# A change to a kernel

A Trainium2 kernel in Tile. Each change is traced through the code before it is run; then its result is given, and at the end why.

## The inputs

From the reference program:

~~~python
D_MODEL = 2048
BATCH = 1
SEQ = 256
DEPTH = 1
MEM_LEN = 256
CHUNK = 64
RET_HEADS = 4
RET_DK = 256
RET_DV = 256
GLA_HEADS = 4
GLA_DK = 128
GLA_DV = 256
GLA_LOWRANK = 16
GLA_TAU = 16.0
MIX_WIDTH = RET_HEADS * RET_DV + GLA_HEADS * GLA_DV
ROPE_BASE = 10000.0
MEM_HEADS = 4
MEM_HEAD_DIM = D_MODEL // MEM_HEADS
N_GROUPS = 4
EXPERTS_PER_GROUP = 8
N_EXPERTS = N_GROUPS * EXPERTS_PER_GROUP
EXPERT_FF = 512
FINE_TOP_K = 2
MOE_BLOCK = 128
LN_EPS = 1e-5
DEEPNORM_ALPHA = (2 * DEPTH) ** 0.25
DEEPNORM_BETA = (8 * DEPTH) ** -0.25
IN_SIZES = (RET_HEADS * RET_DK, RET_HEADS * RET_DK, RET_HEADS * RET_DV, RET_HEADS * RET_DV,
            GLA_HEADS * GLA_DK, GLA_HEADS * GLA_DK, GLA_HEADS * GLA_DV, GLA_HEADS * GLA_DV,
            GLA_LOWRANK)
IN_WIDTH = sum(IN_SIZES)
kernel_name = "hymba_retnet_gla_hmoe_deepnorm"
_drawn_inputs = setup_inputs
def setup_inputs(seed: int = 0) -> dict:
    key = jax.random.key(seed)
    ks = jax.random.split(key, 26)
    nrm = jax.random.normal
    L, D = DEPTH, D_MODEL
    offset = jax.random.randint(ks[2], (BATCH, 1), 0, 1024, dtype=jnp.int32)
    positions = offset + jnp.arange(SEQ, dtype=jnp.int32)[None, :]
    return {
        "x": nrm(ks[0], (BATCH, SEQ, D), jnp.float32),
        "mem": nrm(ks[1], (BATCH, MEM_LEN, D), jnp.float32),
        "positions": positions,
        "w_in": nrm(ks[3], (L, D, IN_WIDTH)) * D ** -0.5,
        "w_gla_a2": nrm(ks[4], (L, GLA_LOWRANK, GLA_HEADS * GLA_DK)) * GLA_LOWRANK ** -0.5,
        "b_gla_a": 0.1 * nrm(ks[5], (L, GLA_HEADS * GLA_DK)),
        "g_gla_norm": 1.0 + 0.02 * nrm(ks[6], (L, GLA_DV)),
        "w_mix_out": nrm(ks[7], (L, MIX_WIDTH, D)) * MIX_WIDTH ** -0.5 * DEEPNORM_BETA,
        "ln1_g": 1.0 + 0.02 * nrm(ks[8], (L, D)),
        "ln1_b": 0.02 * nrm(ks[9], (L, D)),
        "w_mq": nrm(ks[10], (L, D, D)) * D ** -0.5,
        "w_mk": nrm(ks[11], (L, D, D)) * D ** -0.5,
        "w_mv": nrm(ks[12], (L, D, D)) * D ** -0.5,
        "w_mo": nrm(ks[13], (L, D, D)) * D ** -0.5 * DEEPNORM_BETA,
        "ln2_g": 1.0 + 0.02 * nrm(ks[14], (L, D)),
        "ln2_b": 0.02 * nrm(ks[15], (L, D)),
        "w_route_group": nrm(ks[16], (L, D, N_GROUPS)) * D ** -0.5,
        "b_route_group": 0.01 * nrm(ks[17], (L, N_GROUPS)),
        "w_route_expert": nrm(ks[18], (L, D, N_EXPERTS)) * D ** -0.5,
        "b_route_expert": 0.01 * nrm(ks[19], (L, N_GROUPS, EXPERTS_PER_GROUP)),
        "w_exp_gate": nrm(ks[20], (L, N_EXPERTS, D, EXPERT_FF)) * D ** -0.5,
        "w_exp_up": nrm(ks[21], (L, N_EXPERTS, D, EXPERT_FF)) * D ** -0.5,
        "w_exp_down": nrm(ks[22], (L, N_EXPERTS, EXPERT_FF, D)) * EXPERT_FF ** -0.5 * DEEPNORM_BETA,
        "ln3_g": 1.0 + 0.02 * nrm(ks[23], (L, D)),
        "ln3_b": 0.02 * nrm(ks[24], (L, D)),
    }
def setup_inputs(seed=0):
    import zlib
    import numpy as np
    out = dict(_drawn_inputs(seed))
    spreads = {}
    factors = {'b_gla_a': 4.42,
     'g_gla_norm': 8.0,
     'b_route_group': 26.7,
     'b_route_expert': 13.577,
     'ln3_g': 8.314,
     'ln3_b': 8.186}
    for name, (base, spread) in spreads.items():
        noise = np.random.default_rng([zlib.crc32(name.encode()), seed]).standard_normal(out[name].shape)
        drawn = base * np.exp(spread * noise) if base else spread * noise
        out[name] = __import__('jax').numpy.asarray(drawn.astype(out[name].dtype))
    for name, factor in factors.items():
        out[name] = (out[name] * factor).astype(out[name].dtype)
    return out
~~~

## The kernel

This version passes the check below. Parts that the changes do not touch are left out, as marked.

~~~python
import math
from contextlib import ExitStack
import numpy as np
import concourse.bass as bass
import concourse.tile as tile
from concourse import mybir
from concourse.bass import ds
from concourse._compat import with_exitstack
F32 = mybir.dt.float32
F32R = mybir.dt.float32r
BF16 = mybir.dt.bfloat16
I32 = mybir.dt.int32
AF = mybir.ActivationFunctionType
OP = mybir.AluOpType
AX = mybir.AxisListType
PSUM = bass.MemoryType.PSUM
D = 2048
T = 256
EPS = 1e-5
ALPHA = 2.0 ** 0.25
NE = 32
# ... lines 22 to 37 stand in the diff
    return bass.AP(tensor=ap1d.tensor, offset=ap1d.offset + off, ap=[[0, parts], [1, n]])
@with_exitstack
def layer(ctx: ExitStack, tc: tile.TileContext, a, out):
# ... lines 41 to 53 stand in the diff
        return sm.tile(list(shape), dt, name=name, tag="s1", bufs=6)
    def s2(name, shape=(128, 2, T), dt=F32):
        return sm.tile(list(shape), dt, name=name, tag="s2", bufs=9)
    def acc_ps(shape=(128, 512)):
        return ps.tile(list(shape), F32, name="acc", tag="acc")
    def aux_ps(shape):
        return ps.tile(list(shape), F32, name="aux", tag="aux")
    mm = pe.matmul
    x2 = a["x"][0]
# ... lines 63 to 66 left out
    def dense_piece(w, c0, nk, ncol, k0):
        ap = a["w_dense"][len(pieces)].rearrange("p (k f) -> p k f", k=nk)
        specs.append((w, c0, nk, ncol, k0))
        def load():
            t = half([128, nk, ncol], name="wr")
            sp.dma_start(out=t, in_=ap)
            return t
        pieces.append((load, nk, ncol))
        return len(pieces) - 1
    def load_one():
        raws[st_["loaded"]] = pieces[st_["loaded"]][0]()
        st_["loaded"] += 1
    def pump():
# ... lines 80 to 87 stand in the diff
        xraws[i] = load()
        xs[kind] += n
        xs["loaded"] += 1
    def xpump(n=1000):
        while n and xs["loaded"] < len(xpieces):
            _, kind, c = xpieces[xs["loaded"]]
            if xs[kind] + c > lim[kind]:
# ... lines 95 to 97 left out
    def xtake(i):
        while xs["loaded"] <= i:
            xload_one()
        _, kind, n = xpieces[i]
        xs[kind] -= n
        t = xraws.pop(i)
        xpump()
        return t
    def ensure_split(n):
        while st_["split"] < min(n, len(pieces)):
            i = st_["split"]
            _, nk, ncol = pieces[i]
            while st_["loaded"] <= i:
                load_one()
            raw = raws.pop(i)
            hi = half([128, nk, ncol], F32R, name="wh")
            lo = half([128, nk, ncol], F32R, name="wl")
# ... lines 115 to 124 left out
    flags = set()
    def need(f):
        while f not in flags:
            yield False
    bgq2 = []
# ... lines 130 to 149 left out
    def l1_block(ids, xT, evac, nbg=1):
        accs = [acc_ps() for _ in range(2)]
        for q, i in enumerate(ids):
            hi, lo = get_split(i)
            for kc in range(2):
                K = 2 * q + kc
                xt = xT[K // 4][:, K % 4]
                for t in range(2):
                    xh, xl = xt[:, 0, t * 128:(t + 1) * 128], xt[:, 1, t * 128:(t + 1) * 128]
                    mm(accs[t], xh, hi[:, kc], start=(K == 0), stop=False)
                    mm(accs[t], xh, lo[:, kc], start=False, stop=False)
                    mm(accs[t], xl, hi[:, kc], start=False, stop=(K == 15))
            for _ in range(nbg):
                step()
        evac(accs)
    def l2_block(ids, xT, evac, nbg=1, pre=None):
        accs = [acc_ps() for _ in range(2)]
        for q, i in enumerate(ids):
            if pre is not None:
                pre(q)
            hi, lo = get_split(i)
# ... lines 171 to 185 left out
    def l2_sum(dst, acc, scale=None):
        t = s1("l2t")
        if scale is None:
            act.activation(t, acc[:, T:], AF.Copy)
            dve.tensor_tensor(dst, acc[:, :T], t, op=OP.add)
        else:
            act.activation(t, acc[:, T:], AF.Copy, scale=scale)
            dve.scalar_tensor_tensor(dst, acc[:, :T], scale, t, op0=OP.mult, op1=OP.add)
    def l1_ids(w, c0):
        return [dense_piece(w, c0, 2, 512, 2 * q) for q in range(8)]
# ... lines 196 to 202 stand in the diff
    causal = cB[:, 1792:2048]
    ustr = cp.tile([128, 128], BF16, name="ustr")
    pool.iota(ij, pattern=[[1, T]], base=0, channel_multiplier=-1, allow_small_or_imprecise_dtypes=True)
# ... lines 206 to 212 stand in the diff
    ones = cp.tile([128, 128], F32, name="ones")
    pool.memset(ones, 1.0)
# ... lines 215 to 218 left out
    ids = {}
# ... lines 220 to 251 left out
    def make_T(src, dst, affine=None):
        for q in range(8):
            p = aux_ps([128, 2, T])
            for k in range(2):
                kc = 2 * q + k
# ... lines 257 to 262 left out
            else:
                g, b = affine
                f = s2("fT")
                for k in range(2):
                    kc = 2 * q + k
                    act.activation(f[:, k], p[:, k], AF.Identity, scale=g[:, kc:kc + 1], bias=b[:, kc:kc + 1])
                act.activation(d[:, :, 0], f, AF.Copy)
# ... lines 270 to 276 stand in the diff
        dve.tensor_tensor(dst[:, :, 1], src, dst[:, :, 0].bitcast(F32), op=OP.subtract)
    xraw = []
    def load_x(q):
        t = half([128, 4, T], name="xr4")
        sp.dma_start(out=t, in_=a["x_T"][:, 4 * q:4 * q + 4])
        xraw.append(t)
    def first(q):
# ... lines 284 to 290 left out
                    split_x(xT[k][:, c:c + 2], xraw[k][:, c:c + 2])
                ensure_split(k + 1)
# ... lines 293 to 299 stand in the diff
    wa2 = cA[:, 1024:1536]
    bga = cA[:, 1536:2048]
    pool.memset(cA[:, 512:1536], 0.0)
# ... lines 303 to 311 left out
        sp.dma_start(out=wgl[:, :, :16], in_=a["w_gl"])
# ... lines 313 to 315 left out
        sp.dma_start(out=bga, in_=bcast_rows(a["b_gla_a"][0], 512))
        yield True
        sp.dma_start(out=pos_i, in_=bcast_rows(a["positions"][0], T))
        sp.dma_start(out=invf, in_=a["inv_freq"])
        sp.dma_start(out=gnb, in_=bcast_rows(a["g_gla_norm"][0], 256))
        flags.add("small")
        yield True
        sp.dma_start(out=ln2g, in_=a["ln2_g"].rearrange("l (p k) -> (l p) k", k=16))
        sp.dma_start(out=ln2b, in_=a["ln2_b"].rearrange("l (p k) -> (l p) k", k=16))
        yield True
        sp.dma_start(out=wr[:, :, 32:36], in_=a["w_route_group"][0].rearrange("(k p) f -> p k f", p=128))
        sp.dma_start(out=wr[:, :, 0:32], in_=a["w_route_expert"][0].rearrange("(k p) f -> p k f", p=128))
        yield True
        sp.dma_start(out=br[:, 32:36], in_=bcast_rows(a["b_route_group"][0], 4))
        sp.dma_start(out=br[:, 0:32], in_=bcast_rows(a["b_route_expert"][0].rearrange("g e -> (g e)"), 32))
# ... lines 331 to 333 left out
    def bg_consts():
# ... lines 335 to 374 left out
        for h in range(4):
            lg = float(np.log1p(-np.exp2(np.float32(-5.0 - h))).astype(np.float32))
            e = s1("dexp")
            act.activation(e, rel, AF.Exp, scale=lg)
            dve.scalar_tensor_tensor(Dm[:, h], e, 0.0625, causal, op0=OP.mult, op1=OP.mult)
# ... lines 380 to 386 stand in the diff
    rrs = cp.tile([128, 2, 8], F32, name="rrs")
    def bg_gla():
        yield from need("consts")
        pg = aux_ps([128, 512])
        for k in range(4):
            for j in range(4):
                K = 4 * j + k
                mm(pg[32 * j:32 * j + 32].rearrange("p (a b) -> p a b", a=2), wgl[:, K],
                   xT[K // 4][:, K % 4].bitcast(F32), start=(k == 0), stop=(k == 3))
        glr = s1("glr")
# ... lines 397 to 403 stand in the diff
            mm(pz, glr[:, t * 128:(t + 1) * 128], wa2, start=True, stop=True)
            dve.tensor_tensor(ex[:, t], pz, bga, op=OP.add)
# ... lines 406 to 409 left out
        act.activation(ex, ex, AF.Ln, bias=1.0)
        dve.tensor_tensor(la, la, ex, op=OP.subtract)
# ... lines 412 to 418 stand in the diff
            for k in range(2):
                h = 2 * hp + k
                mm(pb[:, k], la[:, 0, h * 128:(h + 1) * 128], causal, start=True, stop=False)
                mm(pb[:, k, 128:], la[:, 1, h * 128:(h + 1) * 128], causal[:, :128], start=False, stop=True)
            act.activation(gb[:, 2 * hp:2 * hp + 2], pb, AF.Copy)
# ... lines 424 to 432 stand in the diff
        Sc = s1("Sc", (128, 2, 4, 32))
        def scores(qs, ks, mi):
# ... lines 435 to 498 left out
        act.activation(S[2], p, AF.Copy)
# ... lines 500 to 506 stand in the diff
                for k in range(2):
                    h = 2 * hp + k
                    vs = slice(1024 + h * 256, 1024 + (h + 1) * 256)
                    if t == 0:
                        mm(po[:, k], S[0][:, h], vt[0][:, vs], start=True, stop=True)
                    else:
                        mm(po[:, k], S[2][:, h], vt[0][:, vs], start=True, stop=False)
# ... lines 514 to 605 left out
    bgq2.append(bg_small())
    bgq.append(bg_consts())
    bgq.append(bg_gla())
    for h in range(4):
        bgq.append(bg_ret(h))
    for h in range(2):
# ... lines 612 to 618 stand in the diff
    for b in range(2):
        l1_block(ids["rv", b], xT, ev_v(512 * b))
    for h in range(4):
        l2_block(ids["rk", h], xT, rotary(h, "k"))
        l2_block(ids["rq", h], xT, rotary(h, "q"))
# ... lines 624 to 630 stand in the diff
    def bg_memT():
        yield True
        yield True
        for q in range(8):
            split_x(memT[q // 2][:, 2 * (q % 2):2 * (q % 2) + 2], mtok[q // 4][:, 2 * (q % 4):2 * (q % 4) + 2])
            yield True
    bgq.append(bg_memT())
# ... lines 638 to 644 stand in the diff
        for i, n in enumerate(("ln1_g", "ln1_b", "ln2_g", "ln2_b")):
            sp.dma_start(out=lnr[16 * i:16 * i + 16], in_=a[n].rearrange("l (k p) -> (l k) p", p=128))
        yield True
        yield from make_T(rows(mixed), mT)
        pl = aux_ps([128, 64])
        pe.transpose(pl, lnr, ident[:64, :64])
        act.activation(lnT, pl, AF.Copy)
        yield True
    bgq.append(bg_mT())
    def ev_k(b):
        def evac(accs):
            for f in range(2):
                i = 2 * b + f
                l2_sum(kT[i // 8][:, i % 8], accs[f])
        return evac
# ... lines 660 to 666 stand in the diff
                act.activation(vm[t][:, 512 * b:512 * b + 512], accs[t], AF.Copy)
# ... lines 668 to 686 stand in the diff
    def ln_rstd(n=4):
# ... lines 688 to 692 left out
    def normalize(h):
        dve.scalar_tensor_tensor(nb1, lnmv[:, :, 0], -1.0, lnrs[:, :, 1], op0=OP.mult, op1=OP.mult)
# ... lines 695 to 703 stand in the diff
    def bg_h1T():
        yield True
        yield True
        yield from make_T(rows(h1), h1T, affine=(lnT[:, 0:16], lnT[:, 16:32]))
        flags.add("h1T")
# ... lines 709 to 721 left out
        for _ in range(5):
# ... lines 723 to 748 left out
    oT = {}
    ISC = 512.0 ** -0.5
    qTs = {}
    def ev_q(b):
        h, hf = divmod(b, 2)
        def evac(accs):
            if hf == 0:
                qTs[h] = [half([128, 4, T], F32R, name="qT") for _ in range(2)]
            for f in range(2):
                t = s1("qs")
                l2_sum(t, accs[f])
                hi, lo = (x[:, 2 * hf + f] for x in qTs[h])
                act.activation(hi, t, AF.Copy)
                dve.tensor_tensor(lo, t, hi.bitcast(F32), op=OP.subtract)
        return evac
    def bg_att(h):
        yield True
        yield from need(("k", h // 2))
        q = qTs[h]
        p = aux_ps([128, 2, T])
        for t in range(2):
            for f in range(4):
                i = 4 * h + f
                qh, ql = (x[:, f, t * 128:(t + 1) * 128] for x in q)
                kh, kl = (x[i // 8][:, i % 8] for x in (kH, kL))
# ... lines 774 to 788 left out
        pp = aux_ps([128, 2, T])
        for m in range(2):
            for t in range(2):
                pe.transpose(pp[:, m, t * 128:(t + 1) * 128], pr[:, t, m * 128:(m + 1) * 128], ident)
        pH, pL = s2("pH", dt=F32R), s2("pL", dt=F32R)
        act.activation(pH, pp, AF.Copy)
        dve.tensor_tensor(pL, pp, pH.bitcast(F32), op=OP.subtract)
# ... lines 796 to 802 stand in the diff
                i = 4 * h + 2 * fp + k
                for m in range(2):
                    vh, vl = (x[m][:, i * 128:(i + 1) * 128] for x in (vH, vL))
# ... lines 806 to 808 left out
            d = oT[h][:, 2 * fp:2 * fp + 2]
            act.activation(d[:, :, 0], po, AF.Copy)
            dve.tensor_tensor(d[:, :, 1], po, d[:, :, 0].bitcast(F32), op=OP.subtract)
# ... lines 812 to 818 stand in the diff
        for c in range(0, D, 512):
            x, xh, xl = (y[:, c:c + 512] for y in f)
            act.activation(xh, x, AF.Copy)
            pool.tensor_tensor(xl, x, xh.bitcast(F32), op=OP.subtract)
            yield True
    def bg_kv():
        for n in range(2):
            for _ in split_unit(kT[n], kH, kL, [128, 8, T], f"k{n}"):
                yield True
                if n:
                    yield True
            flags.add(("k", n))
            if n == 0:
                for t in range(2):
                    yield from split_unit(vm[t], vH, vL, [128, D], f"v{t}")
                flags.add("v")
    bgq2.append(bg_kv())
    bgq2.append(bg_affine(h1, a["ln1_g"][0], a["ln1_b"][0]))
    st_["ahead"] = 2
    for b in range(8):
        l2_block(ids["mq", b], h1T, ev_q(b))
        if b % 2:
            bgq.append(bg_att(b // 2))
    att = list(bgq)
    rt = ctx.enter_context(tc.tile_pool(name="rt", bufs=1))
    def r(shape, name):
        return rt.tile([128] + shape, F32, name=name)
# ... lines 846 to 854 left out
        sp.dma_start(out=lnrow[16 * i:16 * i + 16], in_=a[n].rearrange("l (k p) -> (l k) p", p=128))
# ... lines 856 to 884 left out
        dve.scalar_tensor_tensor(d, d, ALPHA, acc, op0=OP.mult, op1=OP.add)
    def mo_stats(t, c0, n):
        for c in range(c0, c0 + n, 256):
            dve.bn_stats(lnst[:, t, c // 256], h1[t][:, c:c + 256])
    par = []
    def bg_mo(c0, n, accs):
        for t in range(2):
            mo_evac(t, c0, n, accs[t])
            mo_stats(t, c0, n)
        yield True
# ... lines 895 to 915 stand in the diff
        def load():
            src = dn_rows(e)[:, k, c0:c0 + n]
            if kind == "s":
                ts = [s2("dn", (128, 512)) for _ in range(n // 512)]
# ... lines 920 to 960 stand in the diff
        step()
        for g in list(par):
            if next(g, None) is None:
# ... lines 964 to 970 stand in the diff
    def mo_piece(i, b, h, kp):
        hi, lo = get_split(i)
        for kc in range(2):
            xt = oT[h][:, 2 * kp + kc]
            K = 4 * h + 2 * kp + kc
            for t in range(2):
                xh, xl = xt[:, 0, t * 128:(t + 1) * 128], xt[:, 1, t * 128:(t + 1) * 128]
                mm(accs[b][t], xh, hi[:, kc], start=(K == 0), stop=False)
                mm(accs[b][t], xh, lo[:, kc], start=False, stop=False)
                mm(accs[b][t], xl, hi[:, kc], start=False, stop=(K == 15))
    for h in range(3):
        for kp in range(2):
            for b in range(3):
                mo_piece(ids["mo", h, b, kp], b, h, kp)
# ... lines 985 to 991 stand in the diff
            mo_piece(ids["mo", 3, b, kp], b, 3, kp)
            mo_step()
        par.append(bg_mo(512 * b, 512, accs[b]))
    pa = {b: [(aux_ps if b == 6 else acc_ps)([128, 256]) for _ in range(2)] for b in (6, 7)}
    for n, (b, q) in enumerate(MOQ):
        hi, lo = get_split(ids["mo", b][q])
        for kc in range(4):
            K = 4 * q + kc
            xt = oT[q][:, kc]
            for t in range(2):
                xh, xl = xt[:, 0, t * 128:(t + 1) * 128], xt[:, 1, t * 128:(t + 1) * 128]
# ... lines 1003 to 1011 stand in the diff
        if (b, q) == (6, 3):
            par.append(bg_mo(1536, 256, pa[6]))
# ... lines 1014 to 1020 stand in the diff
    h2 = h1
# ... lines 1022 to 1038 left out
    for _ in range(20):
# ... lines 1040 to 1063 left out
        dve.tensor_reduce(m, src, axis=AX.X, op=OP.max)
        dve.tensor_tensor(oh, src, bc(m[:, :, :, None], R5), op=OP.is_equal)
        dve.tensor_tensor(oh, oh, bc(desc[:, None, None, :], R5), op=OP.mult)
        dve.tensor_reduce(k, oh, axis=AX.X, op=OP.max)
# ... lines 1068 to 1082 left out
    for _ in range(4):
        mm(warm[:, :128], ident, ident, start=True, stop=True)
    rk1 = r([2, NE], "rk1")
    dve.scalar_tensor_tensor(rk1, prk, 1.0, A, op0=OP.add, op1=OP.mult)
    def onehot(dst, e0, n):
        dve.tensor_tensor(dst, bc(io1[:, None, None, :], [2, n, CAP]),
# ... lines 1089 to 1100 stand in the diff
        m = 4 if e0 else 2
        for q in range(16 // m):
            p = aux_ps([128, m, n * CAP])
# ... lines 1104 to 1106 left out
            for k in range(m):
                kc = m * q + k
# ... lines 1109 to 1115 left out
    for _ in range(3):
# ... lines 1117 to 1148 left out
        dve.tensor_reduce(cmx, pct, axis=AX.X, op=OP.max)
        dve.tensor_scalar(thr, thr, cmx, None, op0=OP.is_lt)
        dve.tensor_reduce(nov, thr, axis=AX.X, op=OP.add)
        dve.tensor_scalar(nit, nov, float(NE), None, op0=OP.mult)
        yield True
    def overflow():
        n = nc.values_load(nit[0:1, 0:1], min_val=0, max_val=8 * NE,
                           skip_runtime_bounds_check_because="a sum of eight comparisons times NE")
        with tc.If(n > 0):
            with tc.For_i(0, n, 1) as i:
# ... lines 1159 to 1180 left out
                for kc in range(16):
                    dve.tensor_scalar(ox[:, kc], px[:, kc], ln2g[:, kc:kc + 1], ln2b[:, kc:kc + 1],
                                      op0=OP.mult, op1=OP.add)
                pt = aux_ps([CAP, T])
                for t in range(2):
                    pe.transpose(pt[:, t * 128:(t + 1) * 128], oG[:, t], ident)
                oGT = s1("oGT", (CAP, T))
# ... lines 1188 to 1196 stand in the diff
                hh = sm.tile([128, 128], F32, name="ehh", tag="e", bufs=1)
                act.activation(hh, pgu[0], AF.Silu)
                dve.tensor_tensor(hh, pgu[1], hh, op=OP.mult)
                ph = aux_ps([128, 128])
                pe.transpose(ph, hh, ident)
                hht = sm.tile([128, 128], F32, name="eht", tag="et", bufs=1)
                act.activation(hht, ph, AF.Copy)
# ... lines 1204 to 1218 left out
    ov1 = r([CAP], "ov1")
    pool.iota(ov1, pattern=[[1, CAP]], base=1, channel_multiplier=0, allow_small_or_imprecise_dtypes=True)
    fo = []
    def row_bcast(i, c):
        p = aux_ps([128, 512])
        for k in range(4):
            r0 = 16 * i + 4 * c + k
# ... lines 1226 to 1232 stand in the diff
            for t in range(2):
                dve.scalar_tensor_tensor(fo[t][:, sl], h2[t][:, sl], ALPHA, g, op0=OP.mult, op1=OP.mult)
                dve.scalar_tensor_tensor(fo[t][:, sl], b, ALPHA, fo[t][:, sl], op0=OP.mult, op1=OP.add)
# ... lines 1236 to 1243 stand in the diff
        yield True
        odd = s1("odd", (6, 4))
        oi = odd[:, 0:1].bitcast(I32)
# ... lines 1247 to 1253 stand in the diff
        yield True
        for c in range(4):
            for i in range(2):
                act.activation(gb3[i][:, c * 512:c * 512 + 512], row_bcast(2 + i, c), AF.Copy)
            yield True
    ys, GT = {}, {}
# ... lines 1260 to 1287 left out
    LAST = NE - 1
    for e in range(NE):
        for x in batches[1:]:
            if x[0] == e + 2:
                bgq.append(gather(*x))
        while e not in xe:
# ... lines 1294 to 1303 stand in the diff
            overflow()
        if e == LAST - 2:
            bgq.append(bg_gb3())
        gu_ids, dn_ids = eids[e]
        pg = acc_ps([128, 256])
        if e == 1:
            bgq.append(bg_gates())
        for q in range(8):
# ... lines 1312 to 1322 stand in the diff
            if e or q > 3:
# ... lines 1324 to 1335 stand in the diff
        dve.tensor_tensor(hh, pg[:64], hh, op=OP.mult)
        step()
# ... lines 1338 to 1340 left out
        hht = sm.tile([128, 4, 32], F32, name="eht", tag="et", bufs=1)
        act.activation(hht.rearrange("p (a b) t -> p b a t", a=2), pt.rearrange("p b (a t) -> p b a t", a=2), AF.Copy)
# ... lines 1343 to 1345 left out
        py = acc_ps()
        n = 0
        for i in dn_ids:
            for w in xtake(i):
                k, j = divmod(n, 4)
# ... lines 1351 to 1357 stand in the diff
        if e % GB == GB - 1:
            bgq.append(combine(tuple(range(e - GB + 1, e + 1))))
        if e == LAST - 1:
            bgq.append(combine(tuple(range(LAST - LAST % GB, LAST))))
    drain()
    g3, b3, row3 = gb3
# ... lines 1364 to 1366 left out
    def down(i):
        c0, n = LASTC[i]
        py = acc_ps([128, n])
# ... lines 1370 to 1375 left out
    def finish(i):
        c0, n = LASTC[i]
# ... lines 1378 to 1407 left out
        sp.dma_start(out=out[0, t * 128:(t + 1) * 128, sl], in_=fo[t][:, sl])
# ... lines 1409 to 1417 left out
    for i, (t, c) in enumerate((t, c) for t in range(2) for c in range(3)):
        sl = slice(c * 512, (c + 1) * 512)
        p = acc_ps()
        mm(p, nbT[:, t * 128:(t + 1) * 128], row3[:, sl], start=True, stop=True)
        dve.scalar_tensor_tensor(fo[t][:, sl], fo[t][:, sl], lnrs[:, t, 1:2], p, op0=OP.mult, op1=OP.add)
        store(t, sl)
        if i == 1:
# ... lines 1425 to 1431 stand in the diff
    f = np.float32(10000.0) ** (-np.arange(half, dtype=np.float32) / np.float32(half))
    return {"inv_freq": f.astype(np.float32).reshape(128, 1)}
# ... lines 1434 to 1445 stand in the diff
    import concourse.bacc as bacc
    from concourse.bass_utils import run_bass_kernel_spmd
    nc = bacc.Bacc("TRN2", target_bir_lowering=False, num_devices=1, dynamic_dma_scratch_size=2048)
    arrays, aps = {}, {}
    inputs = {n: np.asarray(v) for n, v in inputs.items()}
    feed = {n: np.ascontiguousarray(inputs[n]) for n in _INS}
    feed.update(_consts())
# ... lines 1453 to 1460 left out
    for i, (w, c0, nk, n, k0) in enumerate(specs):
# ... lines 1462 to 1464 left out
~~~

## The check

Each version is built for the chip and then run in the instruction-level simulator with its race detector on. The run must end, and the outputs must be finite and agree with the reference within bounds. A version can fail by a data race, a semaphore race, a deadlock, NaN or inf, wrong values, a read of memory that it has not written, or a refusal by the build. The simulator fills memory that was never written with NaN and refuses most reads of bytes that still belong to an earlier tile. Tile gives a tile its slot at its first write; tiles of one tag take their slots in the order in which the code first writes them, while other ready work may be reordered; a deadlock over slots is found when the kernel is built. The race detector takes semaphore waits and drains, with what follows from them, as order. Queue order serves between TensorE's matmuls and transposes, except in the row-tile case below; on another engine it does not order a compute instruction's write after an earlier compute instruction's read, whatever the distance. It also counts as data races, when nothing orders them, two engines on one PSUM bank and 32-partition quadrant, reads included; two matmuls from different row tiles of one tiling mode into one bank and quadrant; and two Pool instructions in which different Q7 cores both read or both write the same 16 partitions, the cores being counted from each operand's start partition. A wait on an engine's compute instruction covers its earlier compute instructions. Most reads of SBUF or PSUM bytes last written under another tensor's name are refused, padding included.

## Change 1, to the kernel above

~~~diff
--- before.py
+++ after.py
@@ -22,16 +22,14 @@
 FF = 512
 CAP = 32
 FIRST = 32
-NU = 17
+NP = 8
+NQ = 3
 NH = 12
-NP = 3
-U1 = 9
-U2 = 7
-NSPLIT = 4
 ND = 272
 OVERFLOW = True
 MOQ = [(6, 0), (6, 1), (7, 0), (6, 2), (6, 3), (7, 1), (7, 2), (7, 3)]
 MOH = [4, 4, 4, 4, 5, 8, 10, 12]
+MOP = [5, 5, 5, 5, 5, 6, 6, 7]
 MOX = [0, 0, 1, 0, 0, 1, 9, 9]
 LASTC = [(0, 512), (512, 512), (1024, 512), (1536, 256), (1792, 256)]
 def bcast_rows(ap1d, n, off=0, parts=128):
@@ -41,13 +39,15 @@
     nc = tc.nc
     pe, act, dve, pool, sp = nc.tensor, nc.scalar, nc.vector, nc.gpsimd, nc.sync
     cp = ctx.enter_context(tc.tile_pool(name="cp", bufs=1))
-    up = ctx.enter_context(tc.tile_pool(name="up", bufs=NU))
+    pp = ctx.enter_context(tc.tile_pool(name="pp", bufs=NP))
     hp_ = tc.alloc_tile_pool(name="hp", bufs=NH, side="right")
     sm = ctx.enter_context(tc.tile_pool(name="sm", bufs=2))
     ps = ctx.enter_context(tc.tile_pool(name="ps", bufs=4, space=PSUM))
     ctx.enter_context(tc.manual_schedule())
-    def unit(shape, dt=F32, name="u"):
-        return up.tile(shape, dt, name=name, tag="u")
+    def pair(shape, dt=F32, name="p"):
+        return pp.tile(shape, dt, name=name, tag="p")
+    def single(shape, dt=F32, name="s8"):
+        return sm.tile(shape, dt, name=name, tag="s8", bufs=1)
     def half(shape, dt=F32, name="h"):
         return hp_.tile(shape, dt, name=name, tag="h")
     def s1(name, shape=(128, T), dt=F32):
@@ -80,8 +80,8 @@
         while st_["loaded"] < len(pieces) and st_["loaded"] - st_["split"] < st_["raw"]:
             load_one()
     xpieces, xraws = [], {}
-    xs = dict(loaded=0, u=0, h=0, s=0, p=0)
-    lim = dict(u=0, h=0, s=0, p=0)
+    xs = dict(loaded=0, h=0, s=0, p=0, q=0)
+    lim = dict(h=0, s=0, p=0, q=0)
     def xload_one():
         i = xs["loaded"]
         load, kind, n = xpieces[i]
@@ -196,7 +196,8 @@
     def l2_ids(w, c0):
         return [dense_piece(w, c0, 4, 256, 4 * q) for q in range(4)]
     ident = cp.tile([128, 128], F32, name="ident")
-    cB = unit([128, D], name="cB")
+    cBA = pair([128, 2, D], name="cBA")
+    cB, cA = cBA[:, 0], cBA[:, 1]
     sincos = cB[:, 0:512].rearrange("p (a b) -> p a b", a=2)
     Dm = cB[:, 512:1536].rearrange("p (h n) -> p h n", h=4)
     ij = cB[:, 1536:1792]
@@ -206,7 +207,7 @@
     dve.tensor_scalar(ident, ij[:, :128], 0.0, None, op0=OP.is_equal)
     dve.tensor_scalar(ustr, ij[:, :128], 0.0, None, op0=OP.is_gt)
     warm = aux_ps([128, 128])
-    for _ in range(6):
+    for _ in range(12):
         mm(warm, ident, ident, start=True, stop=True)
     eps_t = cp.tile([128, 1], F32, name="eps_t")
     pool.memset(eps_t, EPS)
@@ -270,7 +271,8 @@
                 dve.tensor_tensor(d[:, :, 1], f, d[:, :, 0].bitcast(F32), op=OP.subtract)
             yield True
     def split_T(name):
-        return [unit([128, 4, 2, T], F32R, name=f"{name}{i}") for i in range(4)]
+        ts = [pair([128, 2, 4, 2, T], F32R, name=f"{name}{i}") for i in range(2)]
+        return [t[:, i] for t in ts for i in range(2)]
     xT = split_T("xT")
     def split_x(dst, src):
         act.activation(dst[:, :, 0], src, AF.Copy)
@@ -293,7 +295,6 @@
         if q == 2:
             st_["raw"], st_["ahead"] = 2, 3
             pump()
-    cA = unit([128, D], name="cA")
     pos_i = cA[:, 0:T].bitcast(I32)
     gnb = cA[:, T:2 * T]
     wgl = cA[:, 512:1024].rearrange("p (k f) -> p k f", k=16)
@@ -380,7 +381,8 @@
             yield True
         flags.add("consts")
         yield True
-    gqk = unit([128, 2, 4, T], name="gqk")
+    gl0 = pair([128, 2, D], name="gqk")
+    gqk = gl0[:, 0].rearrange("p (a h t) -> p a h t", a=2, h=4)
     vt, mixed = [], []
     rstat = cp.tile([128, 2, 4, 2], F32, name="rstat")
     gss = cp.tile([128, 2, 4], F32, name="gss")
@@ -397,7 +399,7 @@
         l2_sum(glr, pg)
         yield True
         yield True
-        lx = unit([128, 2, 2, 512], name="lx")
+        lx = gl0[:, 1].rearrange("p (a t f) -> p a t f", a=2, t=2)
         la, ex = lx[:, 0], lx[:, 1]
         for t in range(2):
             pz = aux_ps([128, 512])
@@ -412,7 +414,8 @@
         yield True
         yield True
         yield True
-        gbE = unit([128, 2, 4, T], name="gbE")
+        gl1 = pair([128, 2, D], name="gbE")
+        gbE = gl1[:, 0].rearrange("p (a h t) -> p a h t", a=2, h=4)
         gb, E = gbE[:, 0], gbE[:, 1]
         for hp in range(2):
             pb = aux_ps([128, 2, T])
@@ -424,9 +427,10 @@
         yield True
         yield from need("gqk")
         gq, gk = gqk[:, 0], gqk[:, 1]
-        Sa = unit([128, 3, 4, 128], name="Sa")
+        Sa = gl1[:, 1, :1536].rearrange("p (c h n) -> p c h n", c=3, h=4)
         S = [Sa[:, c] for c in range(3)]
-        QK = [unit([128, 2, 4, T], name=f"QK{i}") for i in range(2)]
+        gl2 = pair([128, 2, 2, 4, T], name="QK")
+        QK = [gl2[:, i] for i in range(2)]
         QL = [t[:, 0] for t in QK]
         KL = [t[:, 1] for t in QK]
         levels = [1, 2, 4, 8, 16, 32, 64]
@@ -500,7 +504,8 @@
         yield True
         yield from need("gv")
         if not mixed:
-            mixed.extend(unit([128, D], name=f"mixed{t}") for t in range(2))
+            mx_ = pair([128, 2, D], name="mixed")
+            mixed.extend(mx_[:, t] for t in range(2))
         for hp in range(2):
             for t in range(2):
                 po = aux_ps([128, 2, 256])
@@ -612,7 +617,8 @@
         l2_block(ids["gq", h], xT, ev_gqk(0, h), nbg=h, pre=None if h else first)
         l2_block(ids["gk", h], xT, ev_gqk(1, h))
     flags.add("gqk")
-    vt.extend(unit([128, D], name=f"vt{t}") for t in range(2))
+    vt_ = pair([128, 2, D], name="vt")
+    vt.extend(vt_[:, t] for t in range(2))
     for b in range(2):
         l1_block(ids["gv", b], xT, ev_v(1024 + 512 * b))
     flags.add("gv")
@@ -624,7 +630,8 @@
         assert "gla" in flags
     for b in range(2):
         l1_block(ids["rg", b], xT, ev_gate(512 * b, False))
-    mtok = [unit([128, 8, T], name=f"mtok{t}") for t in range(2)]
+    mt_ = pair([128, 2, 8, T], name="mtok")
+    mtok = [mt_[:, t] for t in range(2)]
     for t in range(2):
         sp.dma_start(out=mtok[t], in_=a["mem_T"][:, 8 * t:8 * t + 8])
     memT = split_T("memT")
@@ -638,7 +645,8 @@
     for b in range(2):
         l1_block(ids["gg", b], xT, ev_gate(1024 + 512 * b, True))
     drain()
-    kT = [unit([128, 8, T], name=f"kT{i}") for i in range(2)]
+    kT_ = pair([128, 2, 8, T], name="kT")
+    kT = [kT_[:, i] for i in range(2)]
     mT = split_T("mT")
     def bg_mT():
         lnr = s1("lnr", (64, 128))
@@ -660,7 +668,8 @@
     for b in range(8):
         l2_block(ids["mk", b], memT, ev_k(b))
     drain()
-    vm = [unit([128, D], name=f"vm{t}") for t in range(2)]
+    vm_ = pair([128, 2, D], name="vm")
+    vm = [vm_[:, t] for t in range(2)]
     def ev_vm(b):
         def evac(accs):
             for t in range(2):
@@ -668,19 +677,18 @@
         return evac
     for b in range(3):
         l1_block(ids["mv", b], memT, ev_vm(b))
-    h1 = [unit([128, D], name=f"h1_{t}") for t in range(2)]
+    h1_ = pair([128, 2, D], name="h1")
+    h1 = [h1_[:, t] for t in range(2)]
     lnst = cp.tile([128, 2, 8, 6], F32, name="lnst")
     lnmv = cp.tile([128, 2, 2], F32, name="lnmv")
     lnrs = cp.tile([128, 2, 2], F32, name="lnrs")
-    def load_res(b):
-        xr = unit([128, 2, 1024], name="xr")
-        sp.dma_start(out=xr, in_=x2.rearrange("(t p) d -> p t d", p=128)[:, :, 1024 * b:1024 * b + 1024])
-        return xr
-    def ev_mix(b, xr):
+    xres = pair([128, 2, D], name="xr")
+    sp.dma_start(out=xres, in_=x2.rearrange("(t p) d -> p t d", p=128))
+    def ev_mix(b):
         def evac(accs):
             for t in range(2):
                 d = h1[t][:, 512 * b:512 * b + 512]
-                dve.scalar_tensor_tensor(d, xr[:, t, (b % 2) * 512:(b % 2) * 512 + 512], ALPHA, accs[t],
+                dve.scalar_tensor_tensor(d, xres[:, t, b * 512:b * 512 + 512], ALPHA, accs[t],
                                          op0=OP.mult, op1=OP.add)
                 dve.bn_stats(lnst[:, t, b], d)
         return evac
@@ -695,9 +703,7 @@
         act.activation(h[1], h[1], AF.Identity, scale=lnrs[:, 1, 1:2], bias=nb1[:, 1:2])
         dve.tensor_scalar(h[0], h[0], lnmv[:, 0, 0:1], lnrs[:, 0, 1:2], op0=OP.subtract, op1=OP.mult)
     for b in range(4):
-        if b % 2 == 0:
-            xr = load_res(b // 2)
-        l1_block(ids["mix", b], mT, ev_mix(b, xr))
+        l1_block(ids["mix", b], mT, ev_mix(b))
     ln_rstd()
     normalize(h1)
     h1T = split_T("h1T")
@@ -796,7 +802,9 @@
         yield True
         yield True
         yield from need("v")
-        oT[h] = unit([128, 4, 2, T], F32R, name="oT")
+        if h % 2 == 0:
+            o_ = pair([128, 2, 4, 2, T], F32R, name="oT")
+            oT[h], oT[h + 1] = o_[:, 0], o_[:, 1]
         for fp in range(2):
             po = aux_ps([128, 2, T])
             for k in range(2):
@@ -812,7 +820,8 @@
             yield True
     kH, kL, vH, vL = [], [], [], []
     def split_unit(src, his, los, shape, name):
-        hi, lo = (unit(shape, F32R, name=name + x) for x in "HL")
+        hl = pair([128, 2] + shape[1:], F32R, name=name)
+        hi, lo = hl[:, 0], hl[:, 1]
         his.append(hi)
         los.append(lo)
         f = [x.rearrange("p a b -> p (a b)") if len(shape) == 3 else x for x in (src, hi, lo)]
@@ -895,21 +904,26 @@
         if n == 512:
             yield True
         yield from bg_router(c0 // 128, n // 128)
-    wg, wu, wd = a["w_exp_gate"][0], a["w_exp_up"][0], a["w_exp_down"][0]
+    wd = a["w_exp_down"][0]
     eids = {}
     def xpiece(load, kind, n):
         xpieces.append((load, kind, n))
         return len(xpieces) - 1
-    def gu_piece(e, q, split=False):
+    wgu = a["w_gu"]
+    def gu_piece(e, q):
         def load():
-            src = (wg if q % 2 else wu)[e].rearrange("(p k) f -> p k f", k=16)
-            k0, n = 4 * (q // 2), 2 if split else 4
-            ts = [(half if split else unit)([128, n, FF], name="gu") for _ in range(4 // n)]
+            t = pair([128, 8, FF], name="gu")
+            sp.dma_start(out=t.rearrange("p k f -> p (k f)"), in_=wgu[e, q])
+            return [t[:, k] for k in range(8)]
+        return xpiece(load, "p", 1)
+    def gu_part(e, q, s):
+        def load():
+            ts = [half([128, 2, FF], name="gu") for _ in range(2)]
             for i, t in enumerate(ts):
-                sp.dma_start(out=t, in_=src[:, k0 + n * i:k0 + n * i + n])
-            return [t[:, k] for t in ts for k in range(n)]
-        return xpiece(load, *(("h", 2) if split else ("u", 1)))
-    pairs = []
+                c = 2048 * s + 1024 * i
+                sp.dma_start(out=t.rearrange("p k f -> p (k f)"), in_=wgu[e, q][:, c:c + 1024])
+            return [t[:, k] for t in ts for k in range(2)]
+        return xpiece(load, "h", 2)
     def dn_rows(e):
         return wd[e].rearrange("(p k) f -> p k f", k=4)
     def dn_piece(e, k, c0, n, kind):
@@ -920,41 +934,41 @@
                 for i, t in enumerate(ts):
                     sp.dma_start(out=t, in_=src[:, 512 * i:512 * i + 512])
                 return ts
-            t = (unit if kind == "u" else half)([128, n], name="dn")
+            t = half([128, n], name="dn")
             sp.dma_start(out=t, in_=src)
             return [t[:, c:c + 512] for c in range(0, n, 512)]
         return xpiece(load, kind, n // 512 if kind == "s" else 1)
-    def dn_pair(e, i):
+    qq = []
+    def dn_pair(e, i, kind="q"):
         def load():
-            t = pairs[0].tile([128, 2, D], F32, name="dp", tag="p")
+            t = pair([128, 2, D], name="dp") if kind == "p" else qq[0].tile([128, 2, D], F32, name="dp", tag="q")
             sp.dma_start(out=t, in_=dn_rows(e)[:, 2 * i:2 * i + 2])
             return [t[:, k, c:c + 512] for k in range(2) for c in range(0, D, 512)]
-        return xpiece(load, "p", 1)
+        return xpiece(load, kind, 1)
+    lastw = []
     def dn_cols(c0, n):
         def load():
-            t = unit([128, 4, n], name="dn")
-            sp.dma_start(out=t, in_=a["w_last"][:, 4 * c0:4 * c0 + 4 * n].rearrange("p (k f) -> p k f", k=4))
+            if c0 % 1024 == 0:
+                lastw.append(qq[0].tile([128, 4 * 1024], F32, name="dl", tag="q"))
+            c = c0 % 1024
+            t = lastw[-1][:, 4 * c:4 * c + 4 * n]
+            sp.dma_start(out=t, in_=a["w_last"][:, 4 * c0:4 * c0 + 4 * n])
+            t = t.rearrange("p (k f) -> p k f", k=4)
             return [t[:, k] for k in range(4)]
-        return xpiece(load, "u", 1)
-    early = []
-    for e in range(NE):
-        gu = [gu_piece(e, q, split=(e == 1 and q >= 8 - NSPLIT)) for q in range(len(early) if e == 1 else 0, 8)]
-        if e == NE - 1:
-            dn = [dn_cols(c0, n) for c0, n in LASTC]
-        elif e > 1:
-            dn = [dn_pair(e, i) for i in range(2)]
-        elif e:
-            gu = early + gu
-            dn = [dn_piece(e, 0, 0, D, "u"), dn_piece(e, 1, 0, 1024, "s"), dn_piece(e, 1, 1024, 1024, "s")]
-            dn += [dn_piece(e, k, 0, D, "u") for k in (2, 3)]
-        else:
-            dn = [dn_piece(e, 0, 0, D, "u")]
-            for n, (k, c) in enumerate((k, c) for k in range(1, 4) for c in range(2)):
-                if n == 5:
-                    early = [gu_piece(1, q) for q in range(2)]
-                dn.append(dn_piece(e, k, 1024 * c, 1024, "h" if n < 4 else "s"))
-        eids[e] = gu, dn
-    lim["u"] = NU - 10
+        return xpiece(load, "q", int(c0 % 1024 == 0))
+    g0 = [gu_piece(0, q) for q in range(4)]
+    d0 = [dn_piece(0, k, c, 1024, "h") for k in range(2) for c in (0, 1024)]
+    g1 = [gu_piece(1, 0)]
+    d0 += [dn_piece(0, k, c, 1024, "h") for k in range(2, 4) for c in (0, 1024)]
+    g1 += [gu_piece(1, 1)]
+    g13 = [gu_part(1, 3, s) for s in range(2)]
+    g1 += [gu_piece(1, 2), g13]
+    d1 = [dn_piece(1, k, c, n, "s") for k, c, n in ((0, 0, D), (1, 0, 1024), (1, 1024, 1024))] + [dn_pair(1, 1, "p")]
+    eids[0], eids[1] = (g0, d0), (g1, d1)
+    for e in range(2, NE):
+        gu = [gu_piece(e, q) for q in range(4)]
+        eids[e] = gu, [dn_cols(c0, n) for c0, n in LASTC] if e == NE - 1 else [dn_pair(e, i) for i in range(2)]
+    lim["p"] = 2
     nstep = 0
     def mo_step():
         nonlocal nstep
@@ -964,7 +978,7 @@
                 par.remove(g)
         nstep += 1
         if not bgq:
-            lim["u"] = max(lim["u"], NU - 6)
+            lim["p"] = max(lim["p"], 5)
         if nstep % (2 if nstep < 16 else 1) == 0:
             xpump(1)
     accs = [[acc_ps() for _ in range(2)], [acc_ps() for _ in range(2)], [aux_ps([128, 512]) for _ in range(2)]]
@@ -985,7 +999,7 @@
                 mo_step()
     drain(bgq)
     bgq.clear()
-    lim.update(u=NU - 6, h=4, s=4)
+    lim.update(p=5, h=4, s=4)
     assert "affine" in flags
     for b in range(3):
         for kp in range(2):
@@ -1003,9 +1017,7 @@
                 mm(pa[b][t], xh, hi[:, kc], start=(K == 0), stop=False)
                 mm(pa[b][t], xh, lo[:, kc], start=False, stop=False)
                 mm(pa[b][t], xl, hi[:, kc], start=False, stop=(K == 15))
-        if b == 7:
-            lim["u"] += 1
-        lim["h"] = MOH[n]
+        lim["p"], lim["h"] = MOP[n], MOH[n]
         xpump(MOX[n])
         if n < 7:
             mo_step()
@@ -1014,7 +1026,7 @@
             next(par[-1])
             act.activation(lnrs[:, 0, 0:1], eps_t, AF.Sqrt)
     pa = pa[7]
-    lim.update(u=NU - 3, h=NH, s=6)
+    lim.update(p=7, h=NH, s=6)
     xpump()
     drain()
     assert not any(next(g, False) for g in par)
@@ -1089,12 +1101,17 @@
                           bc(rk1[:, :, e0:e0 + n, None], [2, n, CAP]), op=OP.is_equal)
     GB = 4
     NB = NE // GB
-    batches = [(4 * b, 4) for b in range(NB)]
+    batches = [(0, 2), (2, 2)] + [(4 * b, 4) for b in range(1, NB)]
+    yz = {}
     xe = {}
+    xe0 = []
     def gather(e0, n):
         P = s1("P", (128, 2, n, CAP))
         onehot(P, e0, n)
-        t_ = unit([128, 16, n * CAP], name="xe")
+        if e0 == 0:
+            xe0.append(single([128, 16, 4 * CAP], name="xe"))
+        t_ = xe0[0] if e0 < 4 else yz[e0 // GB - 1][:, 1].rearrange("p (k s) -> p k s", k=16)
+        t_ = t_[:, :, (e0 % 4) * CAP:(e0 % 4) * CAP + n * CAP]
         for i in range(n):
             xe[e0 + i] = t_[:, :, i * CAP:(i + 1) * CAP]
         yield True
@@ -1188,9 +1205,10 @@
                 act.activation(oGT, pt, AF.Copy)
                 pgu = [acc_ps([128, 128]) for _ in range(2)]
                 for kc in range(16):
-                    for pg, ww in zip(pgu, (wg, wu)):
+                    for pg, c in zip(pgu, (2048, 0)):
                         w = s2("ow", (128, 512))
-                        pool.dma_start(out=w, in_=ww[ds(e, 1)].rearrange("o (p k) f -> p (o k) f", k=16)[:, kc])
+                        c += 512 * (kc % 4)
+                        pool.dma_start(out=w, in_=wgu[ds(e, 1)].rearrange("o q p f -> p (o q) f")[:, kc // 4, c:c + 512])
                         for j in range(4):
                             mm(pg[32 * j:32 * j + 32], ox[:, kc], w[:, 128 * j:128 * j + 128],
                                start=(kc == 0), stop=(kc == 15))
@@ -1226,7 +1244,8 @@
             mm(p[:, k * 128:(k + 1) * 128], ident[:64, r0:r0 + 1].to_broadcast([64, 128]), lnrow, start=True, stop=True)
         return p
     def bg_resid():
-        fo.extend(unit([128, D], name=f"fo{t}") for t in range(2))
+        fo_ = pair([128, 2, D], name="fo")
+        fo.extend(fo_[:, t] for t in range(2))
         for c in range(4):
             sl = slice(c * 512, c * 512 + 512)
             g, b = row_bcast(0, c), row_bcast(1, c)
@@ -1236,8 +1255,9 @@
             yield True
     gb3 = []
     def bg_gb3():
-        gb3.extend(unit([128, D], name=n) for n in ("g3", "b3"))
-        raw, r3 = unit([6, D], name="raw3"), unit([6, D], F32R, name="row3")
+        g_, r_ = pair([128, 2, D], name="gb3"), pair([6, 2, D], name="raw3")
+        gb3.extend(g_[:, i] for i in range(2))
+        raw, hi, r3 = r_[:, 0], r_[:, 1].bitcast(F32R), single([6, D], F32R, name="row3")
         gb3.append(r3)
         for i, k, n in ((0, 4, "ln3_g"), (4, 2, "ln3_b")):
             sp.dma_start(out=raw[i:i + k], in_=bcast_rows(a[n][0], D, parts=k))
@@ -1247,7 +1267,6 @@
         dve.tensor_scalar(oi, pi[:6, 1, 0:1], 1, None, op0=OP.bitwise_and)
         dve.tensor_copy(odd[:, 1:2], oi)
         dve.tensor_scalar(odd[:, 2:3], odd[:, 1:2], -2.0, 1.0, op0=OP.mult, op1=OP.add)
-        hi = unit([6, D], F32R, name="hi3")
         act.activation(hi, raw, AF.Copy)
         act.activation(raw, raw, AF.Copy, scale=odd[:, 1:2])
         dve.scalar_tensor_tensor(r3, hi.bitcast(F32), odd[:, 2:3], raw, op0=OP.mult, op1=OP.add)
@@ -1294,10 +1313,12 @@
             step()
         if e == LAST:
             bgq.append(slots((LAST,)))
+        if e == 0:
+            lim["p"] = 6
         if e == 2:
-            lim["u"] = U1
+            lim["p"] = 4
         if e == LAST - 4:
-            lim["u"] = U2
+            lim["p"] = 3
         if e == 3:
             bgq.append(bg_resid())
         if e == 5 and OVERFLOW:
@@ -1312,11 +1333,12 @@
             if e == 0 and 0 < q < 7:
                 next(first)
             if q % 2 == 0:
-                wup, wgate = xtake(gu_ids[q]), xtake(gu_ids[q + 1])
+                g = gu_ids[q // 2]
+                w8 = xtake(g[0]) + xtake(g[1]) if type(g) is list else xtake(g)
             for k in range(2 * (q % 2), 2 * (q % 2) + 2):
                 kc = 4 * (q // 2) + k
                 for j in range(4):
-                    w = (wup if j < 2 else wgate)[k].rearrange("p (f c) -> p f c", c=4)
+                    w = w8[k + 4 * (j // 2)].rearrange("p (f c) -> p f c", c=4)
                     mm(pg[32 * j:32 * j + 32].rearrange("p (f c) -> p f c", c=2), xe[e][:, kc],
                        w[:, :, 2 * (j % 2):2 * (j % 2) + 2],
                        start=(kc == 0), stop=(kc == 15))
@@ -1324,12 +1346,10 @@
                 step()
             if e == LAST and q < 4:
                 step()
-        if e == 0:
-            lim["u"] = NU - 5
         if e == 1:
             hp_.release()
-            pairs.append(ctx.enter_context(tc.tile_pool(name="pp", bufs=NP, side="right", reuse_waits="tile")))
-            lim["p"] = NP
+            qq.append(ctx.enter_context(tc.tile_pool(name="qq", bufs=NQ, side="right", reuse_waits="tile")))
+            lim["q"] = NQ
             xpump()
         hh = sm.tile([64, 256], F32, name="ehh", tag="e", bufs=1)
         act.activation(hh, pg[64:], AF.Silu)
@@ -1351,7 +1371,8 @@
                 mm(py[32 * j:32 * j + 32], hht[:, 32 * k:32 * k + 32], w, start=(k == 0), stop=(k == 3))
                 n += 1
         if e % GB == 0:
-            ys[e // GB] = unit([128, D], name="ys")
+            yz[e // GB] = pair([128, 2, D], name="yz")
+            ys[e // GB] = yz[e // GB][:, 0]
         for j in range(4):
             act.activation(ys[e // GB][32 * (e % GB):32 * (e % GB) + 32, 512 * j:512 * j + 512],
                            py[32 * j:32 * j + 32], AF.Copy)
@@ -1425,7 +1446,7 @@
             store(1, slice(1536, D))
     return specs
 _INS = ["x", "positions", "w_gla_a2", "b_gla_a", "g_gla_norm", "ln1_g", "ln1_b", "ln2_g", "ln2_b",
-        "w_route_group", "b_route_group", "w_route_expert", "b_route_expert", "w_exp_gate", "w_exp_up", "w_exp_down",
+        "w_route_group", "b_route_group", "w_route_expert", "b_route_expert", "w_exp_down",
         "ln3_g", "ln3_b"]
 def _consts():
     half = 128
@@ -1434,12 +1455,14 @@
 def _rows(m, c0, n, k0, nk):
     return m[128 * k0:128 * (k0 + nk), c0:c0 + n].reshape(nk, 128, n).transpose(1, 0, 2).reshape(128, nk * n)
 def _layout(inputs):
+    gate, up = (inputs[n][0].reshape(NE, 128, 4, 2048) for n in ("w_exp_gate", "w_exp_up"))
     last = inputs["w_exp_down"][0][NE - 1].reshape(128, 4, D)
     return {
         "x_T": _rows(inputs["x"][0].T, 0, T, 0, 16).reshape(128, 16, T),
         "mem_T": _rows(inputs["mem"][0].T, 0, T, 0, 16).reshape(128, 16, T),
         "w_gl": _rows(inputs["w_in"][0], 7168, 16, 0, 16).reshape(128, 16, 16),
         "w_last": np.concatenate([last[:, :, c:c + n].reshape(128, 4 * n) for c, n in LASTC], axis=1),
+        "w_gu": np.stack([up, gate], axis=3).transpose(0, 2, 1, 3, 4).reshape(NE, 4, 128, 4096),
         "w_dense": np.empty((ND, 128, 1024), np.float32),
     }
 def kernel(**inputs):
~~~

### Trace

1. The hunks in order.
 - Constants: `NU` units of 8 KiB become `NP = 8` pairs of 16 KiB; `NQ = 3`, and `MOP` is new.
 - Pools: tag "p", plus tag "s8" with one buffer; `xs`/`lim` lose "u" and gain "q".
 - `cB` and `cA` share `cBA`; the warm-up goes from 6 to 12 matmuls; `split_T` gives two pairs.
 - `gqk`/`lx`, `gbE`/`Sa` and the two `QK` tiles each share a pair. So do `mixed`, `vt`, `mtok`, `kT`, `vm` and `h1`; `xres` is one load.
 - `oT` is one pair per two heads, and each H/L split one pair.
 - Expert weights: `w_gu` from the host, `gu_part` in halves, `dn_pair` in "q" or "p", `dn_cols` in two shared tiles.
 - `lim["p"]` schedule; batches start (0,2),(2,2); `xe` lives in `xe0` or in the second half of `yz`.
 - The overflow loads, `fo`, `gb3`, `raw3`, `row3`, the gate/up consumer, `_INS` and `_layout`.

2. Space. The old unit pool was 17 × 8 = 136 KiB. The new one is 8 × 16 = 128 KiB plus "s8". `single([128, 16, 4 * CAP])` is 2048 × 4 = 8 KiB and `[6, D]` is also 8 KiB, so 136 KiB. The right side was 12 × 4 = 48 KiB, then 3 × 16 = 48 KiB, and stays so. No growth.

3. `w_gu` layout. `reshape(NE,128,4,2048)` puts row p·16+4q+k at [p, q, 512k]. The stack and transpose give [e, q, p, up 2048 | gate 2048]. `gu_piece` views this as eight 512-column rows, up in 0–3 and gate in 4–7. The consumer reads `w8[k + 4 * (j // 2)]`: j=0,1 up, j=2,3 gate, kc = 4q+k. Trips q=0 (k=0,1), q=3 (piece 1, k=2,3) and q=7 (piece 3, k=2,3) agree. `gu_part` s=0 reads columns 0 and 1024 (up), s=1 2048 and 3072 (gate), and `xtake(g[0]) + xtake(g[1])` joins them in that order.

4. Overflow loads. `zip(pgu, (2048, 0))` makes pgu[0] the gate, and `act.activation(hh, pgu[0], AF.Silu)` wants the gate. kc=5 gives group 1, column 512 past the base, which matches step 3.

5. Down weights. Expert 0 takes eight pieces of two 512-column slices: (0,0),(0,1024),…,(3,1024), so n = 0..15 matches `divmod(n, 4)`. Expert 1 gives 4+2+2 and then the pair's 8. `dn_cols`: 0 and 512 fill [0:2048] and [2048:4096] of one tile; 1024, 1536 and 1792 fill [0:2048], [2048:3072] and [3072:4096] of the next. The source slice 4·c0 has the same length each time. Loads run in order, so `lastw[-1]` is the right tile.

6. Halves. d0 uses 8 and g13 uses 4, together 12 = `NH`; all are consumed before `hp_.release()` in expert 1. "q" has limit 0 until `qq` exists, and the first q piece belongs to expert 2. Expert 1's "s" total is 8 against limit 6, so the third piece loads when the first (4) is taken. That delays, and does not block.

7. Pair slots, first phase. cBA 1, xT 2, gl0, gl1, gl2, vt, mixed: 8. `mtok` and `memT` need three more, and `assert "gla" in flags` precedes them, so the three gl pairs have had their last accesses emitted. Then cBA, xT 2, vt, mixed, mtok, memT 2 is 8. At the mix: kT, vm, mT 2, memT 2, xres, h1 is 8. Fits.

8. Attention. Is there a ninth? At v1: kT, vm, h1, h1T 2, k0, v0, v1 is 8. After v1, vm goes and k1 makes 8 again. Could `oT[0]` come before k1 and strand it? After v1's last yield, one `next` does `flags.add("v")` and runs straight into `split_unit(kT[1], …)`, whose first chunk is written before its yield. `bg_att` waits on "v", so k1's first write always precedes oT's.

9. `oT[0]` itself is then the ninth and needs `kT` to go, which the fourth k1 chunk reads on ScalarE and Pool. The Trainium skill's PSUM page gives ScalarE a strict FIFO queue. Since `manual_schedule` keeps the written order on each engine, an oT write emitted ahead of that chunk's `act.activation(xh, x, AF.Copy)` would therefore wait on something behind itself; h1T, another release, waits for mq evacuations that ScalarE also does. Does it come ahead? k1 chunks are two yields apart, so the fourth falls six calls after "v". How `step` shares turns between bgq and bgq2, and the yields inside `bg_att` between scores and `pp`, stand in lines left out. The printed lines neither show the bad order nor exclude it; this stays a risk.

10. Output projection. h1, oT 2, k1, v0, v1 plus limit 2 is 8. When bgq is empty: h1, oT 2, 5. `MOP` reaches 6 at n=5, which is (7,1), the last use of oT[1], so the first oT pair goes; 7 at n=7, after (7,3). Each sum is 8.

11. Expert loop. e=0: h2, yz0 and 6. From e=2, limit 4: h2, fo, yz0, yz1 and 4 is 8 at e=4. yz0 ends with expert 7's xe reads, and yz2 is written at the end of e=8. At e=29: fo, yz6, yz7, gb3, raw3 and 3 is 8, h2 having ended with the gather queued at e=26.

12. Gathers. (2,2) is queued at e=0 into the other columns of `xe0`. (4,4) is queued at e=2 into yz0, created at e=0; (28,4) at e=26 into yz6, created at e=24. Slices of 32 columns with 16 rows of 128 fit the 2048-wide half. The first gather keeps m=2, so kc = 2q, 2q+1 arrive as consumed. PSUM tiles become [128,2,64] and [128,4,64], each within a 2 KiB bank.

13. `row3` takes "s8" after expert 3's last read of `xe0`. `raw` rows 0–3 and 4–5 are loaded; `hi` is written through an F32R view and read back under the same tile. `Sa` uses 1536 columns, 3·4·128, leaving 512 unread. Every new half is written before it is read, as its old tile was.

14. Weighing. Layout, indices and space agree, and slot sums reach exactly 8 at each printed stage. The riskiest new access is the first write of `oT[0]`, which now waits for `kT`; the line that orders it is `flags.add("v")` running into k1's split, with the rest resting on unseen pacing. The forecast is a pass, with a slot deadlock at build as the main alternative.

Verdict before the run: it passes the check (chance of passing: 69 in 100).

### Result

The version deadlocked.

~~~text
DeadlockException: Deadlock detected!
Tile oT_5688 (needed by I-5702, InstActivation from kernel.py::818) is waiting for a slot of tag 'p' of pool 'pp' (bufs=8); all of that tag's slots are held by h1T0_5020, h1T1_5021, h1_4406, k0_5273, k1_5663, kT_3126, v0_5396, v1_5507.
If the tiles on a line above must be live at the same time, raise bufs= for their tag or give some of them another tag.
  line 1481, in kernel: with tile.TileContext(nc) as tc:
~~~

## Trying a fix

Step 9 found this fault: `oT_5688` is the ninth tile on tag 'p' (bufs=8), and `kT_3126` is the release that its first write overtakes. A repair must emit all of k1's split before `flags.add("v")`.

~~~diff
--- before.py
+++ after.py
@@ -834,6 +834,5 @@
         for n in range(2):
             for _ in split_unit(kT[n], kH, kL, [128, 8, T], f"k{n}"):
-                yield True
-                if n:
+                if n == 0:
                     yield True
             flags.add(("k", n))
@@ -841,5 +840,7 @@
                 for t in range(2):
                     yield from split_unit(vm[t], vH, vL, [128, D], f"v{t}")
-                flags.add("v")
+        flags.add("v")
+        for _ in range(8):
+            yield True
     bgq2.append(bg_kv())
     bgq2.append(bg_affine(h1, a["ln1_g"][0], a["ln1_b"][0]))
~~~

All four k1 chunks now precede "v" in one call, so every read of `kT` stands before the first write of `oT[0]`. The flag comes at the same call as before, and eight later yields keep the turn of `bg_affine`. The second oT pair can take k0's slot. No tile is added. The remaining risk is a fault in the expert phase, where the sums also reach 8. Chance of passing: 77 in 100.

The patched version passed the check.

The run confirms that emitting the k1 split before "v" removes the deadlock; the patched version was not run on a chip. The cause's "must emit all of k1's split before `flags.add("v")`" is too strong: a wait on ("k", 1) before `oT` would give the same order. The patch cures the fault and gives up the k1 chunks' spacing; no run tested the eight trailing yields alone.

## Why change 1 failed

The message gives the rule: a tile waits until a slot of its tag is released. The instruction that releases the slot must therefore not wait, directly or through other instructions, for that tile's first write. Standing behind that write on the same engine is such a wait where `manual_schedule` keeps the written order, as it does in this kernel.

Before the change `oT[0]` needed no such order. Units were freed singly: h1 2, h1T 4, k0 2, v 4, k1 2 and the second `kT` 1 make 15 of `NU = 17`, so `oT[0]` had a free unit.

On a chip. The build stops while the instructions are being ordered, so no program exists and nothing reaches a chip.

The trace in hindsight. Step 9 reached the mechanism and left the order open because the turns stood in left-out lines. Step 14 then wrote "slot sums reach exactly 8 at each printed stage". Step 9's own sum was nine, so that sentence is false.

Step 14 also named `flags.add("v")` as the line that orders the write. In the failing version that line puts only k1's first chunk ahead of `oT`; no printed line orders chunks two to four ahead, and Step 14 left them to unseen pacing. The patched version makes the flag cover all four.

The printed code showed the gap. `yield from need("v")` is the last wait before `oT`, while head 0's earlier wait is for ("k", 0), set eight V chunks before "v". No printed wait holds `oT` until the fourth k1 chunk, which comes six calls after "v". How `step` shares the turns, and some of the lines inside `bg_att`, are left out, so the printed code shows that the bad order is possible, and the message shows that it came about. Step 8, which counts this stage, did not compare the old spare of two units with the new none.

To carry over. When small slots are merged into larger ones and a tag becomes exactly full under `manual_schedule`, find for each new tile the instruction that frees its slot, and check that neither it nor anything it waits on stands behind the new tile's first write; where they share an engine, a flag or program order can put the release first, or `bufs=` can be raised or some of the tiles given another tag; a flag set when a background split starts does not cover its later chunks.
